# A change to a kernel

A Trainium2 kernel in Tile for eight cores. Each change is traced through the code before it is run; then its result is given, and at the end why.

## The inputs

From the reference program:

~~~python
D_MODEL = 2048
BATCH = 1
SEQ = 256
DEPTH = 2
HEAD_DIM = 128
Q_BLOCK = 128
NORM_EPS = 1e-6
FOX_HEADS = 8
FOX_W = FOX_HEADS * HEAD_DIM
DIFF_HEADS = 4
DIFF_V_DIM = 2 * HEAD_DIM
DIFF_QK_W = DIFF_HEADS * 2 * HEAD_DIM
DIFF_V_W = DIFF_HEADS * DIFF_V_DIM
MLA_HEADS = 8
MLA_Q_RANK = 512
MLA_KV_RANK = 512
MLA_NOPE = 128
MLA_ROPE = 64
MLA_V = 128
ROPE_THETA = 10000.0
MOBA_HEADS = 8
MOBA_W = MOBA_HEADS * HEAD_DIM
MOBA_BLOCK = 256
MOBA_TOPK = 3
MOBA_Q_CHUNK = 16
MEM_LEN = 256
XATTN_HEADS = 4
XATTN_DIM = 128
XATTN_W = XATTN_HEADS * XATTN_DIM
FFN_DIM = 4 * D_MODEL
AB_IN = 3 * FOX_W + FOX_HEADS + 2 * DIFF_QK_W + DIFF_V_W
AB_OUT = FOX_W + DIFF_V_W
CD_IN = MLA_Q_RANK + MLA_KV_RANK + MLA_ROPE + 3 * MOBA_W
CD_OUT = MLA_HEADS * MLA_V + MOBA_W
N_EVEN = (DEPTH + 1) // 2
N_ODD = DEPTH // 2
kernel_name = 'hybrid_fox_diff_mla_moba_trunk'
_drawn_inputs = setup_float32
def setup_float32(seed: int = 0) -> dict:
    key = jax.random.key(0)
    ks = jax.random.split(key, 20)
    nrm = lambda k, shp, sc: jax.random.normal(k, shp, jnp.float32) * sc
    gain = lambda k, shp: 1.0 + 0.02 * jax.random.normal(k, shp, jnp.float32)
    return {
        'x': nrm(ks[0], (BATCH, SEQ, D_MODEL), 1.0),
        'mem': nrm(ks[1], (BATCH, MEM_LEN, D_MODEL), 1.0),
        'mem_norm': gain(ks[2], (D_MODEL,)),
        'mem_wkv': nrm(ks[3], (D_MODEL, 2 * XATTN_W), D_MODEL ** -0.5),
        'norms': gain(ks[4], (DEPTH, 6, D_MODEL)),
        'xattn_wq': nrm(ks[5], (DEPTH, D_MODEL, XATTN_W), D_MODEL ** -0.5),
        'xattn_wo': nrm(ks[6], (DEPTH, XATTN_W, D_MODEL), XATTN_W ** -0.5),
        'ffn_w1': nrm(ks[7], (DEPTH, D_MODEL, FFN_DIM), D_MODEL ** -0.5),
        'ffn_w2': nrm(ks[8], (DEPTH, FFN_DIM, D_MODEL), FFN_DIM ** -0.5),
        'ab_w_in': nrm(ks[9], (N_EVEN, D_MODEL, AB_IN), D_MODEL ** -0.5),
        'ab_w_out': nrm(ks[10], (N_EVEN, AB_OUT, D_MODEL), AB_OUT ** -0.5),
        'fox_b_f': 2.0 + 0.1 * jax.random.normal(ks[11], (N_EVEN, FOX_HEADS), jnp.float32),
        'diff_lambda': nrm(ks[12], (N_EVEN, 4, HEAD_DIM), 0.1),
        'diff_subln': gain(ks[13], (N_EVEN, DIFF_V_DIM)),
        'cd_w_in': nrm(ks[14], (N_ODD, D_MODEL, CD_IN), D_MODEL ** -0.5),
        'cd_w_out': nrm(ks[15], (N_ODD, CD_OUT, D_MODEL), CD_OUT ** -0.5),
        'mla_q_norm': gain(ks[16], (N_ODD, MLA_Q_RANK)),
        'mla_kv_norm': gain(ks[17], (N_ODD, MLA_KV_RANK)),
        'mla_w_uq': nrm(ks[18], (N_ODD, MLA_Q_RANK, MLA_HEADS * (MLA_NOPE + MLA_ROPE)), MLA_Q_RANK ** -0.5),
        'mla_w_ukv': nrm(ks[19], (N_ODD, MLA_KV_RANK, MLA_HEADS * (MLA_NOPE + MLA_V)), MLA_KV_RANK ** -0.5),
    }
def setup_float32(seed=0):
    import zlib
    import numpy as np
    out = dict(_drawn_inputs(seed))
    spreads = {}
    factors = {'fox_b_f': 27.16, 'diff_subln': 4.027, 'mla_q_norm': 8.0, 'mla_kv_norm': 8.0}
    for name, (base, spread) in spreads.items():
        noise = np.random.default_rng([zlib.crc32(name.encode()), seed]).standard_normal(out[name].shape)
        drawn = base * np.exp(spread * noise) if base else spread * noise
        out[name] = __import__('jax').numpy.asarray(drawn.astype(out[name].dtype))
    for name, factor in factors.items():
        out[name] = (out[name] * factor).astype(out[name].dtype)
    return out
def setup_inputs():
    return {k: jnp.asarray(v).astype(jnp.bfloat16) for k, v in setup_float32(0).items()}
~~~

## The kernel

This version passes the check below. Parts that the changes do not touch are left out, as marked.

~~~python
import math
import ml_dtypes
import numpy as np
import concourse.bass as bass
from concourse import mybir
BF = mybir.dt.bfloat16
FH = mybir.dt.float16
F32 = mybir.dt.float32
ALU = mybir.AluOpType
AF = mybir.ActivationFunctionType
AX = mybir.AxisListType.X
EIGHT = ("core_a", "core_b", "hbm")
# ... lines 13 to 18 left out
CT = 128
NCH = 256 // CT
TS = CT // 8
# ... lines 22 to 28 left out
def _tables():
# ... lines 30 to 34 left out
    bias = np.zeros((8, 128, 768), np.float32)
# ... lines 36 to 50 left out
    eye = np.eye(128, dtype=np.float32)
    fold = np.tile(np.eye(64, dtype=np.float32), (2, 2))
# ... lines 53 to 56 left out
    rope = np.concatenate([cos, cos, -sin, sin], axis=0)
    tri = (np.arange(128)[:, None] <= np.arange(128)[None, :]).astype(np.float32)
    cf = np.concatenate([tri, rope], axis=1).astype(np.float32)
    return bias.reshape(1024, 768).astype(ml_dtypes.bfloat16), scal.reshape(1024, 32), cb, cf
def kernel(tc, ins, outs):
    nc = tc.nc
    V, S, G, T, D = nc.vector, nc.scalar, nc.gpsimd, nc.tensor, nc.sync
# ... lines 64 to 69 left out
    pid = D.partition_id()
    import contextlib
    with contextlib.ExitStack() as es:
# ... lines 73 to 75 left out
        kp = es.enter_context(tc.sbuf_pool(name="work", bufs=1))
        pp = es.enter_context(tc.psum_pool(name="psum", bufs=1))
        def mmps(shape, dtype=F32):
            return pp.tile(shape, dtype, name="mm", tag="mm", bufs=4)
        def chps(c, shape, dtype=F32):
# ... lines 81 to 88 stand in the diff
                    one.ins, chain[-depth].name,
                    mybir.DependencyInfo(mybir.DependencyClass.Sync, mybir.DependencyReason.DATA), reason="pace",
                )
            chain.append(one.ins)
        epsb = cp.tile([128, 1], F32, name="epsb")
# ... lines 94 to 98 left out
        D.dma_start(out=cb[:], in_=d_cb[:, :])
        ident, fold = cb[:, 0:128], cb[:, 128:256]
        def rows(name, src, tag):
            t = kp.tile([NCH * TS, 2048], BF, name=name, tag=tag)
            v = src.rearrange("(c q) d -> c q d", c=NCH)
# ... lines 104 to 114 stand in the diff
        c2048, c256, c512, ones = (consts[:, i, :] for i in range(4))
        onesf = cp.tile([128, 1], F32, name="onesf")
        V.memset(onesf[:], 1.0)
        identh = cp.tile([128, 128], FH, name="identh")
# ... lines 119 to 121 left out
        wqk = wp.tile([128, 16, 2, 256], BF, name="wqk0", tag="wa")
        wv = wp.tile([128, 16, 264], BF, name="wv0", tag="wb")
        for g in range(4):
            k = slice(4 * g, 4 * g + 4)
            wload(wqk[:, k, 0, :], wab[:, k, bass.ds(off, 256)])
            wload(wqk[:, k, 1, :], wab[:, k, bass.ds(off + 1024, 256)])
# ... lines 128 to 139 stand in the diff
        tb = cp.tile([128, 3, 256], BF, name="tb")
        D.dma_start(out=tb[:].rearrange("p a k -> p (a k)"), in_=d_bias[bass.ds(pid * 128, 128), :])
        sc = cp.tile([128, 32], F32, name="sc")
# ... lines 143 to 155 stand in the diff
            wxo.append(wp.tile([128, 4, 2048], BF, name=f"wxo{l}", tag="wy"))
            src = ins["xattn_wq"][l].rearrange("(j p) n -> p j n", p=128)
            for g in range(8):
                wload(wxq[l][:, 2 * g:2 * g + 2, :], src[:, 2 * g:2 * g + 2, :])
            for j in range(8):
                n = slice((j % 2) * 1024, (j % 2 + 1) * 1024)
                wload(wxo[l][:, j // 2, n], ins["xattn_wo"][l, (j // 2) * 128:(j // 2 + 1) * 128, n])
        def load_w1(l):
            t = wp.tile([128, 16, 1024], BF, name=f"w1_{l}", tag="w1")
            src = ins["ffn_w1"][l].rearrange("(j p) n -> p j n", p=128)
            for g in range(16):
                wload(t[:, g, :], src[:, g, :])
            w1.append(t)
        def load_w2(l):
            parts = [
                wp.tile([128, 4, 2048], BF, name=f"w2a{l}", tag=("wa", "wx")[l]),
                wp.tile([128, 2, 2048], BF, name=f"w2b{l}", tag="wb"),
                wp.tile([128, 2, 2048], BF, name=f"w2c{l}", tag="wc"),
            ]
            rows_ = [parts[0][:, k] for k in range(4)] + [t[:, k] for t in parts[1:] for k in range(2)]
            for g in range(16):
                n = slice((g % 2) * 1024, (g % 2 + 1) * 1024)
                wload(rows_[g // 2][:, n], ins["ffn_w2"][l, (g // 2) * 128:(g // 2 + 1) * 128, n])
            w2.append(rows_)
        gt = cp.tile([128, 218], BF, name="gt")
        def gains(i):
            p0 = mmps([128, 128], BF)
            T.transpose(p0[:], gr[i][:], ident)
            n = 128 if i == 0 else 90
            V.tensor_copy(gt[:, 128 * i:128 * i + n], p0[:, 0:n])
        def gcol(i):
            return gt[:, 16 * i:16 * i + 16].unsqueeze(2).to_broadcast([128, 16, TS])
        def rsq(dst, src, n, power=-0.5, bias=epsb):
            tmp = kp.tile([128, n], F32, name="lnt", tag=f"lnt{n}", bufs=2)
            S.activation(tmp[:], src, AF.Ln, bias=bias[:])
            S.activation(dst, tmp[:], AF.Exp, scale=power)
        def small(name, c, dtype=F32, bufs=1):
            return kp.tile([128, 16, TS], dtype, name=name, tag=f"{name}{c}", bufs=bufs)
# ... lines 194 to 205 stand in the diff
                st = t
            r = kp.tile([128, TS], F32, name="r", tag=f"r{c}", bufs=2)
            rsq(r[:], st[:], TS, bias=epsb if extra is None else zero)
            return r[:].unsqueeze(1).to_broadcast([128, 16, TS])
        H = [None] * NCH
        E4 = [None] * NCH
        def gained(c, gi):
            hg = small("hgh", c, FH)
            V.tensor_tensor(hg[:], H[c][:], gcol(gi), ALU.mult)
            return hg
# ... lines 216 to 236 stand in the diff
            H[c] = h
        count = [0] * NCH
        def exchange(c, dst, src, **pat):
            count[c] += 1
            with tc.collective(
                replica_groups=GROUPS, shared_outs=[dst], sems=1, stream=f"s{c}_{count[c] % 3}"
            ) as cc:
                inc = cc.remote_dma_broadcast_einops(dst, src, remote_sem=cc.sems[0], **pat)
                cc.wait_inc(cc.sems[0], inc, acquire=[dst])
        def send_u(c, u, tag="U"):
            t = kp.tile([128, 8, 16 * TS], FH, name="U", tag=f"{tag}{c}")
# ... lines 248 to 254 stand in the diff
            return t
        def project_out(c, w, X, nk, dtype=FH):
            yp = kp.tile([128, 8, 16, TS], dtype, name="yp", tag=f"yp{c}")
            for g in range(4):
# ... lines 259 to 266 stand in the diff
                else:
                    S.activation(dst, src, AF.Copy)
            R = kp.tile([128, 8, 16 * TS], dtype, name="R", tag=f"R{c}")
            exchange(c, R[:], yp[:].rearrange("p s j t -> p s (j t)"), rearrange="R P S F -> S P R F")
            return R
        def total(c, R):
# ... lines 273 to 304 stand in the diff
                for i, co in term:
# ... lines 306 to 375 stand in the diff
            for g in range(2):
# ... lines 377 to 388 stand in the diff
        gsub = cp.tile([128, 2], F32, name="gsub")
        coef = cp.tile([128, 2, 2], F32, name="coef")
        def setup_scalars():
            V.tensor_scalar(gsub[:], gt[:, 216:218], sc[:, 2:3], sc[:, 1:2], ALU.mult, ALU.add)
            lt = kp.tile([128, 2, 128], F32, name="lt", tag="bias0")
            lam4 = lamt[:].rearrange("p (a b d) -> p a b d", a=2, b=2)
            V.tensor_tensor(lt[:], lam4[:, :, 0, :], lam4[:, :, 1, :], ALU.mult)
            ls = cp.tile([128, 2], F32, name="ls")
            V.reduce_sum(ls[:], lt[:], axis=AX)
            le = cp.tile([128, 2], F32, name="le")
            S.activation(le[:], ls[:], AF.Exp)
            lam = cp.tile([128, 1], F32, name="lam")
            V.scalar_tensor_tensor(lam[:], le[:, 0:1], LAM_INIT, le[:, 1:2], ALU.add, ALU.subtract)
            V.scalar_tensor_tensor(
                coef[:].rearrange("p a b -> p (a b)"), sc[:, 8:12], lam[:], sc[:, 4:8], ALU.mult, ALU.add
# ... lines 404 to 417 stand in the diff
            az = kp.tile([CT, 8], F32, name="az", tag="az")
            V.scalar_tensor_tensor(az[:], z[:], -1.0, z[:], ALU.mult, ALU.max)
            ez = kp.tile([CT, 8], F32, name="ez", tag="ez")
# ... lines 421 to 425 left out
            V.scalar_tensor_tensor(lf[:], z[:], 0.0, lz[:], ALU.min, ALU.subtract)
            ll = kp.tile([CT, 2, 8], F32, name="ll", tag="ll")
            V.tensor_tensor(ll[:], sc[:CT, 12:28].rearrange("p (a b) -> p a b", a=2),
# ... lines 429 to 439 stand in the diff
                for i in range(2):
                    V.tensor_scalar(CUM[:, i, cs], cps[:, i, :], CUM[:, i, c * CT - 1:c * CT], None, ALU.add)
            nk = CT * (c + 1)
            bias = kp.tile([CT, 2, nk], F32, name="bias", tag=f"bias{c}")
            V.tensor_tensor(bias[:], CUM[:, :, 0:nk], tb[:CT, 0:1, 256 - nk:].to_broadcast([CT, 2, nk]), ALU.add)
            return bias
        def scores(c, parts, scales, bias):
            nk = CT * (c + 1)
# ... lines 448 to 455 stand in the diff
                for i in range(2):
                    V.scalar_tensor_tensor(sb[:, i, :], sp[:, i, :], scales[i], bias[:, i, :], ALU.mult, ALU.add)
            return sb
        def values(c, PT, v):
# ... lines 460 to 495 stand in the diff
            wload(wuq[:, :, 0:192], suq[:, :, bass.ds(pid * 192, 192)])
            wload(wuq[:, :, 192:224], suq[:, :, bass.ds(pid * 192 + 160, 32)])
# ... lines 498 to 505 stand in the diff
        KN = ap.tile([128, 256], FH, name="KN")
        QN = ap.tile([128, 2, 256], FH, name="QN")
        V1 = ap.tile([CT, NCH, 2, 128], FH, name="V1")
        gtf = cp.tile([128, 8], F32, name="gtf")
        wug = []
        def fold_gains():
            V.tensor_copy(gtf[:], gt[:, 208:216])
            t = wp.tile([128, 2, 4, 256], FH, name="wug", tag="wmk")
            wug.extend((t[:, 0], t[:, 1]))
# ... lines 515 to 579 stand in the diff
            sb = scores(c, [
# ... lines 581 to 647 stand in the diff
                for j in range(8):
                    T.transpose(px[:, j * 128:(j + 1) * 128], hb[:, 8 * g + j, :], ident)
                if g:
                    V.tensor_copy(tok[:, g * 1024:(g + 1) * 1024], px[:])
                else:
                    S.activation(tok[:, g * 1024:(g + 1) * 1024], px[:], AF.Copy)
# ... lines 654 to 656 stand in the diff
~~~

## The check

Each version is built for the chip and then run in the instruction-level simulator with its race detector on. The run must end, and the outputs must be finite and agree with the reference within bounds. A version can fail by a data race, a semaphore race, a deadlock, NaN or inf, wrong values, a read of memory that it has not written, or a refusal by the build. The simulator fills memory that was never written with NaN and refuses most reads of bytes that still belong to an earlier tile. Tile gives a tile its slot at its first write; tiles of one tag take their slots in the order in which the code first writes them, while other ready work may be reordered; a deadlock over slots is found when the kernel is built. The race detector takes semaphore waits and drains, with what follows from them, as order. Queue order serves between TensorE's matmuls and transposes, except in the row-tile case below; on another engine it does not order a compute instruction's write after an earlier compute instruction's read, whatever the distance. It also counts as data races, when nothing orders them, two engines on one PSUM bank and 32-partition quadrant, reads included; two matmuls from different row tiles of one tiling mode into one bank and quadrant; and two Pool instructions in which different Q7 cores both read or both write the same 16 partitions, the cores being counted from each operand's start partition. A wait on an engine's compute instruction covers its earlier compute instructions. Most reads of SBUF or PSUM bytes last written under another tensor's name are refused, padding included.

## Change 1, to the kernel above

~~~diff
--- before.py
+++ after.py
@@ -81,8 +81,37 @@
             return pp.tile(shape, dtype, name="ch", tag=f"ch{c}", bufs=2)
         def first_last(i, n):
             return dict(start=i == 0, stop=i == n - 1)
+        clock = [0.0]
+        def mm(o, lhsT, rhs, **flags):
+            n = math.prod(o.shape[1:])
+            clock[0] += max(0.027, n / 1950.0) * (4 if rhs.dtype == F32 else 1)
+            T.matmul(o, lhsT, rhs, **flags)
+        def chain_in(w):
+            return (0, clock[0] + w)
+        def bulk_in(w):
+            return (2, clock[0] + w)
+        done = set()
+        stage = [0] * (NCH + 1)
+        def interleave(threads):
+            state = [[(2, 0.0), n, t] for n, t in enumerate(threads)]
+            while state:
+                free = [x for x in state if not isinstance(x[0], str)]
+                for x in state:
+                    if isinstance(x[0], str) and x[0] in done:
+                        x[0] = (0, clock[0])
+                        free.append(x)
+                now = [x for x in free if x[0][1] <= clock[0]]
+                if now:
+                    x = min(now, key=lambda x: (x[0][0], stage[x[1]], x[1]))
+                else:
+                    x = min(free, key=lambda x: x[0][1])
+                    clock[0] = x[0][1]
+                try:
+                    x[0] = next(x[2])
+                except StopIteration:
+                    state.remove(x)
         chain = []
-        def wload(dst, src, depth=4):
+        def wload(dst, src, depth=3):
             one = D.dma_start(out=dst, in_=src)
             if len(chain) >= depth:
                 tc.add_manual_dep(
@@ -104,11 +133,17 @@
             for c in range(NCH):
                 D.dma_start(out=t[c * TS:(c + 1) * TS, :], in_=v[c, bass.ds(pid * TS, TS), :])
             return t
-        xr = rows("xr", ins["x"][0], "yp0")
+        xr = rows("xr", ins["x"][0], "R0")
+        memr = rows("memr", ins["mem"][0], "R1")
         gr = [kp.tile([128, 128], BF, name=f"gr{i}") for i in range(2)]
         nrows = ins["norms"].rearrange("l n (j p) -> (l n j) p", p=128)
         V.memset(gr[1][:], 0.0)
         D.dma_start(out=gr[0][:], in_=nrows[0:128, :])
+        D.dma_start(out=gr[1][0:64, :], in_=nrows[128:192, :])
+        D.dma_start(out=gr[1][64:80, :], in_=ins["mem_norm"].rearrange("(j p) -> j p", p=128))
+        D.dma_start(out=gr[1][80:84, :], in_=ins["mla_q_norm"].rearrange("a (j p) -> (a j) p", p=128))
+        D.dma_start(out=gr[1][84:88, :], in_=ins["mla_kv_norm"].rearrange("a (j p) -> (a j) p", p=128))
+        D.dma_start(out=gr[1][88:90, :], in_=ins["diff_subln"].rearrange("a (j p) -> (a j) p", p=128))
         consts = cp.tile([128, 4, 128], BF, name="consts")
         for i, v in enumerate((1 / 2048, 1 / 256, 1 / 512, 1.0)):
             V.memset(consts[:, i, :], v)
@@ -128,12 +163,6 @@
             wload(wv[:, k, 0:256], wab[:, k, bass.ds(off + 2048, 256)])
             if g == 0:
                 wload(wv[:, :, 256:264], wab[:, :, 3072:3080])
-                D.dma_start(out=gr[1][0:64, :], in_=nrows[128:192, :])
-                D.dma_start(out=gr[1][64:80, :], in_=ins["mem_norm"].rearrange("(j p) -> j p", p=128))
-                D.dma_start(out=gr[1][80:84, :], in_=ins["mla_q_norm"].rearrange("a (j p) -> (a j) p", p=128))
-                D.dma_start(out=gr[1][84:88, :], in_=ins["mla_kv_norm"].rearrange("a (j p) -> (a j) p", p=128))
-                D.dma_start(out=gr[1][88:90, :], in_=ins["diff_subln"].rearrange("a (j p) -> (a j) p", p=128))
-        memr = rows("memr", ins["mem"][0], "yp1")
         cf = cp.tile([128, 384], F32, name="cf")
         D.dma_start(out=cf[:], in_=d_cf[:, :])
         tri, rope = cf[:, 0:128], cf[:, 128:384]
@@ -143,13 +172,18 @@
         D.dma_start(out=sc[:], in_=d_scal[bass.ds(pid * 128, 128), :])
         bfb = cp.tile([128, 8], BF, name="bfb")
         D.dma_start(out=bfb[:], in_=ins["fox_b_f"][0:1, :].to_broadcast([128, 8]))
-        lamt = kp.tile([128, 512], BF, name="lamt", tag="sb")
+        lamt = kp.tile([128, 512], BF, name="lamt", tag="sb0")
         D.dma_start(out=lamt[:], in_=ins["diff_lambda"].rearrange("a f d -> a (f d)").to_broadcast([128, 512]))
         wo0 = wp.tile([128, 2, 2048], BF, name="wo0", tag="wout")
-        for j in range(2):
-            wload(wo0[:, j], ins["ab_w_out"][0, j * 128:(j + 1) * 128, :])
         wmk = wp.tile([128, 16, 128], BF, name="wmk")
-        wload(wmk[:], ins["mem_wkv"].rearrange("(j p) n -> p j n", p=128))
+        for g in range(4):
+            k = slice(4 * g, 4 * g + 4)
+            wload(wmk[:, k], ins["mem_wkv"].rearrange("(j p) n -> p j n", p=128)[:, k])
+        def load_wo(t, rows_):
+            for j in range(2):
+                for n in (slice(0, 1024), slice(1024, 2048)):
+                    wload(t[:, j, n], rows_(j)[:, n])
+        load_wo(wo0, lambda j: ins["ab_w_out"][0, j * 128:(j + 1) * 128, :])
         wxq, wxo, w1, w2 = [], [], [], []
         def load_x(l):
             wxq.append(wp.tile([128, 16, 512], BF, name=f"wxq{l}", tag=("wx", "wa")[l]))
@@ -194,12 +228,13 @@
         def meansq(c, src):
             sq = small("sq", c, BF)
             S.activation(sq[:], src, AF.Square)
+            yield chain_in(0.45)
             st = chps(c, [128, TS])
             for j in range(16):
-                T.matmul(st[:], c2048, sq[:, j, :], **first_last(j, 16))
+                mm(st[:], c2048, sq[:, j, :], **first_last(j, 16))
             return st
         def rinv(c, src, extra=None):
-            st = meansq(c, src)
+            st = yield from meansq(c, src)
             if extra is not None:
                 t = kp.tile([128, TS], F32, name="msx", tag=f"msx{c}")
                 V.tensor_tensor(t[:], st[:], extra[:], ALU.add)
@@ -216,21 +251,21 @@
         def norm(c, src, gi):
             hg = small("hg", c)
             V.tensor_tensor(hg[:], src, gcol(gi), ALU.mult)
-            r = rinv(c, src)
+            r = yield from rinv(c, src)
             u = small("u", c, FH, bufs=2)
             V.tensor_tensor(u[:], hg[:], r, ALU.mult)
             return u
         def eps_unscaled(c):
-            st = meansq(c, H[c][:])
+            st = yield from meansq(c, H[c][:])
             ms = kp.tile([128, TS], F32, name="ms", tag=f"ms{c}")
             V.tensor_scalar(ms[:], st[:], EPS, None, ALU.add)
             e4 = kp.tile([128, TS], F32, name="e4", tag=f"e4{c}")
             V.scalar_tensor_tensor(e4[:], ms[:], EPS, ms[:], ALU.mult, ALU.mult)
             return e4
         def update(c, y, gi, extra=None):
-            r = rinv(c, y, extra)
             yg = small("yg", c)
             V.tensor_tensor(yg[:], y, gcol(gi), ALU.mult)
+            r = yield from rinv(c, y, extra)
             V.tensor_tensor(yg[:], yg[:], r, ALU.mult)
             h = small("h", c, bufs=2)
             V.tensor_tensor(h[:], H[c][:], yg[:], ALU.add)
@@ -248,7 +283,7 @@
             exchange(c, t[:], u[:].rearrange("p j t -> p (j t)"), repeat="R p f -> S p R f")
             return t[:].rearrange("p r (j t) -> p j r t", t=TS)
         def contiguous(c, U):
-            t = kp.tile([128, 16, CT], FH, name="Uc", tag="Uc")
+            t = kp.tile([128, 16, CT], FH, name="Uc", tag=f"yp{c}")
             for g in range(4):
                 k = slice(4 * g, 4 * g + 4)
                 V.tensor_copy(t[:, k, :].rearrange("p j (r t) -> p j r t", t=TS), U[:, k])
@@ -259,8 +294,10 @@
                 y = mmps([128, 4, CT])
                 for j in range(4):
                     for k in range(nk):
-                        T.matmul(y[:, j, :], w[k][:, (4 * g + j) * 128:(4 * g + j + 1) * 128], X[:, k, :],
+                        mm(y[:, j, :], w[k][:, (4 * g + j) * 128:(4 * g + j + 1) * 128], X[:, k, :],
                                  **first_last(j * nk + k, 4 * nk))
+                    if nk == 8 or j == 3:
+                        yield bulk_in(0)
                 dst, src = yp[:, :, 4 * g:4 * g + 4, :], y[:].rearrange("p j (s t) -> p s j t", t=TS)
                 if g % 2:
                     V.tensor_copy(dst, src)
@@ -273,32 +310,31 @@
             eye = identh[:] if R.dtype == FH else ident
             y = chps(c, [128, 16, TS])
             for s in range(8):
-                T.matmul(y[:].rearrange("p j t -> p (j t)"), eye, R[:, s, :], **first_last(s, 8))
+                mm(y[:].rearrange("p j t -> p (j t)"), eye, R[:, s, :], **first_last(s, 8))
             return y[:]
         def own(t):
             ps = mmps([128, 16, NCH * TS])
             for j in range(16):
-                T.matmul(ps[:, j, :], t[:, j * 128:(j + 1) * 128], ident[0:NCH * TS, 0:NCH * TS], **first_last(j, 16))
+                mm(ps[:, j, :], t[:, j * 128:(j + 1) * 128], ident[0:NCH * TS, 0:NCH * TS], **first_last(j, 16))
             return [ps[:, :, c * TS:(c + 1) * TS] for c in range(NCH)]
         def softmax_pt(c, sb, np_, nk, kb, heads, coefs):
-            nm = kp.tile([128, heads], F32, name="nm", tag="nm", bufs=2)
+            nm = kp.tile([128, heads], F32, name="nm", tag=f"nm{c}")
             V.reduce_max(nm[:np_], sb, axis=AX, negate=True)
-            P = kp.tile([128, heads, nk], FH, name="P", tag="P", bufs=2)
-            sm = kp.tile([128, heads], F32, name="sm", tag="sm", bufs=2)
+            P = kp.tile([128, heads, nk], FH, name="P", tag=f"P{c}")
+            sm = kp.tile([128, heads], F32, name="sm", tag=f"sm{c}")
             for i in range(heads):
                 S.activation(P[:np_, i, :], sb[:, i, :], AF.Exp, bias=nm[:np_, i:i + 1], scale=1.0,
                              accum_out=sm[:np_, i:i + 1])
-            rs = kp.tile([128, heads], F32, name="rs", tag="rs", bufs=2)
+            rs = kp.tile([128, heads], F32, name="rs", tag=f"rs{c}")
             V.reciprocal(rs[:np_], sm[:np_])
-            dg = kp.tile([128, 4, 128], FH, name="dg", tag="dg", bufs=2)
+            dg = kp.tile([128, 4, 128], FH, name="dg", tag=f"dg{c}")
             if coefs is not None:
-                cc = kp.tile([128, 2, 2], F32, name="cc", tag="cc")
+                cc = kp.tile([128, 2, 2], F32, name="cc", tag=f"cc{c}")
                 V.tensor_tensor(cc[:np_], coefs[:np_], rs[:np_].unsqueeze(1).to_broadcast([np_, 2, 2]), ALU.mult)
                 terms = [[(0, cc[:np_, j, 0:1]), (1, cc[:np_, j, 1:2])] for j in range(2)]
             else:
                 terms = [[(i, rs[:np_, i:i + 1])] for i in range(heads)]
-            nt = nk // kb
-            pt = chps(c, [128, nt, len(terms), np_])
+            n_terms = sum(len(x) for x in terms)
             n = 0
             dgs = []
             for term in terms:
@@ -306,70 +342,58 @@
                     V.tensor_scalar(dg[:np_, n, :np_], identh[:np_, :np_], co, None, ALU.mult)
                     dgs.append((i, n))
                     n += 1
+            nt = nk // kb
+            yield chain_in(0.95 + heads * nk / 512 * 1.1 + 0.17 * n_terms)
+            pt = chps(c, [128, nt, len(terms), np_])
             per = len(terms[0])
             seq = [(t, j, q) for t in range(nt) for j in range(len(terms)) for q in range(per)]
             for x, (t, j, q) in enumerate(seq):
                 i, n = dgs[j * per + q]
-                T.matmul(pt[:kb, t, j, :], P[:np_, i, t * kb:(t + 1) * kb], dg[:np_, n, :np_], **first_last(x, len(seq)))
-            PT = kp.tile([128, nt, len(terms), np_], FH, name="PT", tag="PT", bufs=2)
+                mm(pt[:kb, t, j, :], P[:np_, i, t * kb:(t + 1) * kb], dg[:np_, n, :np_], **first_last(x, len(seq)))
+            PT = kp.tile([128, nt, len(terms), np_], FH, name="PT", tag=f"PT{c}")
             S.activation(PT[:kb], pt[:kb], AF.Copy)
+            yield chain_in(0.3 + nt * len(terms) * np_ / 1000)
             return PT
         memK = ap.tile([128, 8, 256], FH, name="memK")
         memV = ap.tile([128, 2, 4, 128], FH, name="memV")
         qz = [ap.tile([128, 640], FH, name=f"qz{c}") for c in range(NCH)]
         for t in qz:
             G.memset(t[:], 0.0)
-        def mem_kv(MU):
-            mk = kp.tile([128, 256], FH, name="mk")
-            kps = mmps([128, 256])
-            n = 0
-            for c in range(NCH):
-                for k in range(16):
-                    T.matmul(kps[:, c * CT:(c + 1) * CT], wmk[:, k, :], MU[c][:, k], **first_last(n, 16 * NCH))
-                    n += 1
-            V.tensor_copy(mk[:], kps[:])
-            exchange(0, memK[:], mk[:], repeat="R p f -> S p R f")
-        def mem_values():
-            for t in range(2):
-                vp = mmps([128, 4, 128], FH)
-                for i in range(4):
-                    T.transpose(vp[:, i, :], memK[:, 4 + i, t * 128:(t + 1) * 128], identh[:])
-                V.tensor_copy(memV[:, t], vp[:])
         def xattn(c, l):
             u = gained(c, 6 * l + 2)
-            r = rinv(c, H[c][:])
+            r = yield from rinv(c, H[c][:])
             qp = chps(c, [128, 4, TS])
             for i in range(4):
                 for k in range(16):
-                    T.matmul(qp[:, i, :], wxq[l][:, k, i * 128:(i + 1) * 128], u[:, k, :],
-                             **first_last(16 * i + k, 64))
+                    mm(qp[:, i, :], wxq[l][:, k, i * 128:(i + 1) * 128], u[:, k, :], **first_last(16 * i + k, 64))
             V.scalar_tensor_tensor(qz[c][:].rearrange("p (i x) -> p i x", i=4)[:, :, 0:TS], qp[:], SCALE,
                                    r[:, 0:4], ALU.mult, ALU.mult)
+            yield chain_in(0.4)
             sp = chps(c, [128, 256])
             for i in range(4):
-                T.matmul(sp[:], qz[c][:, i * 128:(i + 1) * 128], memK[:, i, :], **first_last(i, 4))
-            PT = softmax_pt(c, sp[:].unsqueeze(1), 128, 256, 128, 1, None)
+                mm(sp[:], qz[c][:, i * 128:(i + 1) * 128], memK[:, i, :], **first_last(i, 4))
+            PT = yield from softmax_pt(c, sp[:].unsqueeze(1), 128, 256, 128, 1, None)
             o = chps(c, [128, 4, TS])
             n = 0
             for i in range(4):
                 for t in range(2):
-                    T.matmul(o[:, i, :], memV[:, t, i, :], PT[:, t, 0, 32 * i:32 * i + TS], **first_last(n, 8))
+                    mm(o[:, i, :], memV[:, t, i, :], PT[:, t, 0, 32 * i:32 * i + TS], **first_last(n, 8))
                     n += 1
             ox = kp.tile([128, 4, TS], FH, name="ox", tag=f"ox{c}")
             V.tensor_copy(ox[:], o[:])
+            yield chain_in(0.4)
             y = chps(c, [128, 16, TS])
             for j in range(16):
                 for i in range(4):
-                    T.matmul(y[:, j, :], wxo[l][:, i, j * 128:(j + 1) * 128], ox[:, i, :], **first_last(4 * j + i, 64))
+                    mm(y[:, j, :], wxo[l][:, i, j * 128:(j + 1) * 128], ox[:, i, :], **first_last(4 * j + i, 64))
             return y[:]
         def middle(c, l, R):
-            with tc.high_priority():
-                return middle_(c, l, R)
-        def middle_(c, l, R):
-            update(c, total(c, R), 6 * l + 1)
-            update(c, xattn(c, l), 6 * l + 3)
+            yield from update(c, total(c, R), 6 * l + 1)
+            y = yield from xattn(c, l)
+            yield from update(c, y, 6 * l + 3)
             U = send_u(c, gained(c, 6 * l + 4))
-            E4[c] = eps_unscaled(c)
+            E4[c] = yield from eps_unscaled(c)
+            yield bulk_in(3.6)
             return U
         def ffn(c, l, U):
             hd = kp.tile([128, 8, CT], BF, name="hd", tag=f"hd{c}")
@@ -377,12 +401,16 @@
                 hp = mmps([128, 4, CT])
                 for m in range(4):
                     for k in range(16):
-                        T.matmul(hp[:, m, :], w1[l][:, k, (4 * g + m) * 128:(4 * g + m + 1) * 128], U[:, k],
+                        if k == 8:
+                            yield bulk_in(0)
+                        mm(hp[:, m, :], w1[l][:, k, (4 * g + m) * 128:(4 * g + m + 1) * 128], U[:, k],
                                  **first_last(16 * m + k, 64))
+                    yield bulk_in(0)
                 rl = kp.tile([128, 4, CT], FH, name="rl", tag="rl", bufs=2)
                 S.activation(rl[:], hp[:], AF.Relu)
                 V.tensor_tensor(hd[:, 4 * g:4 * g + 4, :], rl[:], rl[:], ALU.mult)
-            return project_out(c, w2[l], hd, 8, BF)
+            yield bulk_in(1.1)
+            return (yield from project_out(c, w2[l], hd, 8, BF))
         QK = ap.tile([128, 4, 256], FH, name="QK")
         VT = ap.tile([CT, NCH, 256], FH, name="VT")
         CUM = ap.tile([CT, 2, 256], F32, name="CUM")
@@ -404,14 +432,17 @@
             )
         def inproj0(c, U):
             cs = slice(c * CT, (c + 1) * CT)
+            yield (2, max(clock[0], 11.0))
             qk = mmps([128, 4, CT])
             vp = mmps([CT, 264])
             Uc = contiguous(c, U)
             for k in range(16):
+                if k % 4 == 0 and k:
+                    yield (2, max(clock[0], 11.0 + 2.35 * (k // 4)))
                 for m in range(4):
-                    T.matmul(qk[:, m, :], wqk[:, k, m // 2, (m % 2) * 128:(m % 2 + 1) * 128], U[:, k],
-                             **first_last(4 * k + m, 64))
-                T.matmul(vp[:], Uc[:, k, :], wv[:, k, :], **first_last(k, 16))
+                    mm(qk[:, m, :], wqk[:, k, m // 2, (m % 2) * 128:(m % 2 + 1) * 128], U[:, k],
+                       **first_last(4 * k + m, 64))
+                mm(vp[:], Uc[:, k, :], wv[:, k, :], **first_last(k, 16))
             S.activation(QK[:, :, cs], qk[:], AF.Copy)
             z = kp.tile([CT, 8], F32, name="z", tag="z", bufs=2)
             V.tensor_tensor(z[:], vp[:, 256:264], bfb[:CT], ALU.add)
@@ -429,11 +460,12 @@
                             lf[:].unsqueeze(1).to_broadcast([CT, 2, 8]), ALU.mult)
             l2 = kp.tile([CT, 2], F32, name="l2", tag="l2")
             V.reduce_sum(l2[:], ll[:], axis=AX)
-            LB = kp.tile([CT, 2, CT], F32, name="LB", tag="LB")
+            LB = kp.tile([CT, 2, CT], F32, name="LB", tag=f"LB{c}")
             V.tensor_copy(LB[:], l2[:].unsqueeze(2).to_broadcast([CT, 2, CT]))
+            yield chain_in(2.4)
             cps = chps(c, [CT, 2, CT])
             for i in range(2):
-                T.matmul(cps[:, i, :], LB[:, i, :], tri[:CT, :CT], **first_last(i, 2))
+                mm(cps[:, i, :], LB[:, i, :], tri[:CT, :CT], **first_last(i, 2))
             if c == 0:
                 V.tensor_copy(CUM[:, :, cs], cps[:])
             else:
@@ -448,8 +480,8 @@
             sp = chps(c, [CT, 2, nk])
             seq = [(i, q, k) for i, ps in enumerate(parts) for q, k in ps]
             for n, (i, q, k) in enumerate(seq):
-                T.matmul(sp[:, i, :], q, k, **first_last(n, len(seq)))
-            sb = kp.tile([CT, 2, nk], F32, name="sb", tag="sb")
+                mm(sp[:, i, :], q, k, **first_last(n, len(seq)))
+            sb = kp.tile([CT, 2, nk], F32, name="sb", tag=f"sb{c}")
             if scales[0] == scales[1]:
                 V.scalar_tensor_tensor(sb[:], sp[:], scales[0], bias, ALU.mult, ALU.add)
             else:
@@ -460,36 +492,41 @@
             o = chps(c, [128, 2, CT])
             seq = [(j, t) for j in range(2) for t in range(c + 1)]
             for n, (j, t) in enumerate(seq):
-                T.matmul(o[:, j, :], v(t, j), PT[:CT, t, j, :], **first_last(n, len(seq)))
+                mm(o[:, j, :], v(t, j), PT[:CT, t, j, :], **first_last(n, len(seq)))
             return o
         def attn0(c, bias):
             nk = CT * (c + 1)
             cs = slice(c * CT, (c + 1) * CT)
             sb = scores(c, [[(QK[:, i, cs], QK[:, 2 + i, 0:nk])] for i in range(2)], (SCALE, SCALE), bias[:])
-            PT = softmax_pt(c, sb[:], CT, nk, CT, 2, coef[:])
+            PT = yield from softmax_pt(c, sb[:], CT, nk, CT, 2, coef[:])
             o = values(c, PT, lambda t, j: VT[:, t, j * 128:(j + 1) * 128])
-            sq = kp.tile([128, 2, CT], BF, name="osq", tag="lsq")
+            sq = kp.tile([128, 2, CT], BF, name="osq", tag=f"bias{c}")
             S.activation(sq[:], o[:], AF.Square)
+            yield chain_in(0.45)
             st = chps(c, [128, CT])
             for j in range(2):
-                T.matmul(st[:], c256, sq[:, j, :], **first_last(j, 2))
+                mm(st[:], c256, sq[:, j, :], **first_last(j, 2))
             ro = kp.tile([128, CT], F32, name="ro", tag="ro")
             rsq(ro[:], st[:], CT, sc[:, 0:1])
             og = kp.tile([128, 2, CT], FH, name="og", tag=f"og{c}")
             for j in range(2):
                 V.scalar_tensor_tensor(og[:, j, :], o[:, j, :], gsub[:, j:j + 1], ro[:], ALU.mult, ALU.mult)
+            yield bulk_in(1.5)
             return og
         L1 = {}
         def load_mixer1():
             wcd = ins["cd_w_in"][0].rearrange("(j p) n -> p j n", p=128)
             wl = wp.tile([128, 16, 256], BF, name="wl", tag="wy")
             wm = wp.tile([128, 16, 3, 128], BF, name="wm", tag="wx")
-            wload(wl[:, :, 0:128], wcd[:, :, bass.ds(pid * 128, 128)])
+            quarters = [slice(4 * g, 4 * g + 4) for g in range(4)]
+            for k in quarters:
+                wload(wl[:, k, 0:128], wcd[:, k, bass.ds(pid * 128, 128)])
             wload(wl[:, :, 128:192], wcd[:, :, 1024:1088])
             wload(wl[:, :, 192:224], wcd[:, :, 1056:1088])
             wload(wl[:, :, 224:256], wcd[:, :, 1024:1056])
-            for i in range(3):
-                wload(wm[:, :, i, :], wcd[:, :, bass.ds(pid * 128 + 1088 + 1024 * i, 128)])
+            for k in quarters:
+                for i in range(3):
+                    wload(wm[:, k, i, :], wcd[:, k, bass.ds(pid * 128 + 1088 + 1024 * i, 128)])
             wuq = wp.tile([128, 4, 256], BF, name="wuq")
             wuk = wp.tile([128, 4, 256], BF, name="wuk")
             suq = ins["mla_w_uq"][0].rearrange("(j p) n -> p j n", p=128)
@@ -498,8 +535,7 @@
             wload(wuq[:, :, 224:256], suq[:, :, bass.ds(pid * 192 + 128, 32)])
             wload(wuk[:], ins["mla_w_ukv"][0].rearrange("(j p) n -> p j n", p=128)[:, :, bass.ds(pid * 256, 256)])
             wo1 = wp.tile([128, 2, 2048], BF, name="wo1", tag="wout")
-            for j in range(2):
-                wload(wo1[:, j], ins["cd_w_out"][0][bass.ds(pid * 128 + 1024 * j, 128), :])
+            load_wo(wo1, lambda j: ins["cd_w_out"][0][bass.ds(pid * 128 + 1024 * j, 128), :])
             L1.update(wl=wl, wm=wm, wuq=wuq, wuk=wuk, wo1=wo1)
         MQK = ap.tile([128, 2, 256], FH, name="MQK")
         KR = ap.tile([128, 256], FH, name="KR")
@@ -515,65 +551,73 @@
             for i, w in enumerate((L1["wuq"], L1["wuk"])):
                 for j in range(4):
                     V.tensor_scalar(wug[i][:, j, :], w[:, j, :], gtf[:, 4 * i + j:4 * i + j + 1], None, ALU.mult)
-        def latents(c, U):
+        def mixer_in(c, U):
             cs = slice(c * CT, (c + 1) * CT)
             lp = mmps([128, 2, CT])
+            Uc = contiguous(c, U)
             for m in range(2):
                 for k in range(16):
-                    T.matmul(lp[:, m, :], L1["wl"][:, k, m * 128:(m + 1) * 128], U[:, k], **first_last(16 * m + k, 32))
-            lg = kp.tile([128, CT], FH, name="lg", tag=f"lg{c}")
-            S.activation(lg[:], lp[:, 0, :], AF.Copy)
-            LAT = kp.tile([128, 8, CT], FH, name="LAT", tag=f"hd{c}")
-            exchange(c, LAT[:], lg[:], repeat="R p f -> S p R f")
-            kb = kp.tile([128, CT], FH, name="kb", tag="kb")
+                    if k == 8:
+                        yield bulk_in(0)
+                    mm(lp[:, m, :], L1["wl"][:, k, m * 128:(m + 1) * 128], U[:, k], **first_last(16 * m + k, 32))
+                if m == 0:
+                    lg = kp.tile([128, CT], FH, name="lg", tag=f"lg{c}")
+                    S.activation(lg[:], lp[:, 0, :], AF.Copy)
+                    LAT = kp.tile([128, 8, CT], FH, name="LAT", tag=f"hd{c}")
+                    exchange(c, LAT[:], lg[:], repeat="R p f -> S p R f")
+                yield bulk_in(0)
+            kb = kp.tile([128, CT], FH, name="kb", tag=f"kb{c}")
             V.tensor_tensor(kb[:], lp[:, 1, :], rope[:, cs], ALU.mult)
-            kr = chps(c, [128, CT])
-            T.matmul(kr[:], fold, kb[:], start=True, stop=True)
-            V.tensor_copy(KR[:, cs], kr[:])
-            return LAT
-        def moba_in(c, U):
-            cs = slice(c * CT, (c + 1) * CT)
             mq = mmps([128, 2, CT])
             vp = mmps([CT, 128])
-            Uc = contiguous(c, U)
             for k in range(16):
+                if k % 4 == 0:
+                    yield bulk_in(0)
                 for m in range(2):
-                    T.matmul(mq[:, m, :], L1["wm"][:, k, m, :], U[:, k], **first_last(2 * k + m, 32))
-                T.matmul(vp[:], Uc[:, k, :], L1["wm"][:, k, 2, :], **first_last(k, 16))
+                    mm(mq[:, m, :], L1["wm"][:, k, m, :], U[:, k], **first_last(2 * k + m, 32))
+                mm(vp[:], Uc[:, k, :], L1["wm"][:, k, 2, :], **first_last(k, 16))
+            kr = chps(c, [128, CT])
+            mm(kr[:], fold, kb[:], start=True, stop=True)
+            V.tensor_copy(KR[:, cs], kr[:])
             V.tensor_copy(MQK[:, :, cs], mq[:])
             S.activation(V1[:, c, 1, :], vp[:], AF.Copy)
+            yield chain_in(0.3)
+            return LAT
         def mla_up(c, LAT):
             cs = slice(c * CT, (c + 1) * CT)
-            sq = kp.tile([128, 8, CT], BF, name="lsq", tag="lsq")
-            sp = chps(c, [128, 2, CT])
+            sq = kp.tile([128, 8, CT], BF, name="lsq", tag=f"bias{c}")
             for i in range(2):
                 S.activation(sq[:, 4 * i:4 * i + 4, :], LAT[:, 4 * i:4 * i + 4, :], AF.Square)
-                for j in range(4):
-                    T.matmul(sp[:, i, :], c512, sq[:, 4 * i + j, :], **first_last(4 * i + j, 8))
-            ln = kp.tile([128, 2, CT], F32, name="lln", tag="lln")
-            S.activation(ln[:], sp[:], AF.Ln, bias=epsb[:])
-            rr = kp.tile([128, 2, CT], F32, name="lrr", tag="lrr")
-            S.activation(rr[:], ln[:], AF.Exp, scale=-0.5)
-            cps = chps(c, [CT, 1])
-            T.matmul(cps[:], rr[0:1, 1, :], onesf[0:1, 0:1], start=True, stop=True)
-            col = kp.tile([CT, 1], F32, name="lcol", tag="lcol")
-            V.tensor_copy(col[:], cps[:])
             up = mmps([128, 4, CT])
             vp = mmps([CT, 128])
             n = 0
             for k in range(4):
                 for m in range(2):
-                    T.matmul(up[:, m, :], wug[0][:, k, m * 128:(m + 1) * 128], LAT[:, k, :], **first_last(n, 12))
+                    mm(up[:, m, :], wug[0][:, k, m * 128:(m + 1) * 128], LAT[:, k, :], **first_last(n, 12))
                     n += 1
-                T.matmul(up[:, 2, :], wug[1][:, k, 0:128], LAT[:, 4 + k, :], **first_last(n, 12))
+                mm(up[:, 2, :], wug[1][:, k, 0:128], LAT[:, 4 + k, :], **first_last(n, 12))
                 n += 1
-                T.matmul(vp[:], LAT[:, 4 + k, :], wug[1][:, k, 128:256], **first_last(k, 4))
+                mm(vp[:], LAT[:, 4 + k, :], wug[1][:, k, 128:256], **first_last(k, 4))
+            yield chain_in(0.2)
+            sp = chps(c, [128, 2, CT])
+            for i in range(8):
+                mm(sp[:, i // 4, :], c512, sq[:, i, :], **first_last(i, 8))
+            ln = kp.tile([128, 2, CT], F32, name="lln", tag=f"sb{c}")
+            S.activation(ln[:], sp[:], AF.Ln, bias=epsb[:])
+            rr = kp.tile([128, 2, CT], F32, name="lrr", tag=f"lrr{c}")
+            S.activation(rr[:], ln[:], AF.Exp, scale=-0.5)
+            yield chain_in(1.0)
+            cps = chps(c, [CT, 1])
+            mm(cps[:], rr[0:1, 1, :], onesf[0:1, 0:1], start=True, stop=True)
+            col = kp.tile([CT, 1], F32, name="lcol", tag=f"lcol{c}")
+            V.tensor_copy(col[:], cps[:])
             rt = kp.tile([128, CT], F32, name="rt", tag="rt")
             V.tensor_tensor(rt[:], rr[:, 0, :], rope[:, cs], ALU.mult)
             V.tensor_tensor(QN[:, 0, cs], up[:, 0, :], rr[:, 0, :], ALU.mult)
             V.tensor_tensor(QN[:, 1, cs], up[:, 1, :], rt[:], ALU.mult)
             V.tensor_tensor(KN[:, cs], up[:, 2, :], rr[:, 1, :], ALU.mult)
             S.activation(V1[:, c, 0, :], vp[:], AF.Copy, scale=col[:])
+            yield chain_in(1.1)
         def attn1(c):
             nk = CT * (c + 1)
             cs = slice(c * CT, (c + 1) * CT)
@@ -581,67 +625,114 @@
                 [(QN[:, 0, cs], KN[:, 0:nk]), (QN[:, 1, cs], KR[:, 0:nk])],
                 [(MQK[:, 0, cs], MQK[:, 1, 0:nk])],
             ], (MLA_SCALE, SCALE), tb[:CT, 1:3, 256 - nk:])
-            PT = softmax_pt(c, sb[:], CT, nk, CT, 2, None)
+            PT = yield from softmax_pt(c, sb[:], CT, nk, CT, 2, None)
             o = values(c, PT, lambda t, j: V1[:, t, j, :])
             og = kp.tile([128, 2, CT], FH, name="og", tag=f"og{c}")
             V.tensor_copy(og[:], o[:])
+            yield bulk_in(0.55)
             return og
         chunks = range(NCH)
         load_x(0)
         load_w1(0)
         load_w2(0)
-        gains(0)
-        xp = own(xr)
-        U = []
-        for c in chunks:
+        xps = []
+        def memory():
+            while "x sent" not in done:
+                yield "x sent"
+            yield chain_in(0.3)
+            gains(1)
+            mp = own(memr)
+            MU = []
+            mh = [small("mh", c) for c in chunks]
+            for c in chunks:
+                V.tensor_copy(mh[c][:], mp[c])
+            for c in chunks:
+                MU.append((yield from norm(c, mh[c][:], 12)))
+            yield (1, 17.0)
+            MU = [send_u(c, MU[c], tag="R") for c in chunks]
+            while "kv0" not in done:
+                yield "kv0"
+            yield (1, clock[0])
+            mk = kp.tile([128, 256], FH, name="mk")
+            kps = mmps([128, 256])
+            n = 0
+            for c in range(NCH):
+                for k in range(16):
+                    mm(kps[:, c * CT:(c + 1) * CT], wmk[:, k, :], MU[c][:, k], **first_last(n, 16 * NCH))
+                    n += 1
+                yield (1, clock[0])
+            V.tensor_copy(mk[:], kps[:])
+            exchange(0, memK[:], mk[:], repeat="R p f -> S p R f")
+            done.add("mem sent")
+            yield (1, clock[0] + 6.0)
+            for t in range(2):
+                vp = mmps([128, 4, 128], FH)
+                for i in range(4):
+                    T.transpose(vp[:, i, :], memK[:, 4 + i, t * 128:(t + 1) * 128], identh[:])
+                V.tensor_copy(memV[:, t], vp[:])
+                yield (1, clock[0] + 0.2)
+            done.add("mem")
+        def trunk(c):
+            last = c == NCH - 1
+            if c == 0:
+                yield (0, 4.2)
+                gains(0)
+                xps.extend(own(xr))
+            else:
+                yield f"x{c - 1}"
             h = small("h", c, bufs=2)
-            V.tensor_copy(h[:], xp[c])
+            V.tensor_copy(h[:], xps[c])
             H[c] = h
-            U.append(send_u(c, norm(c, h[:], 0)))
-        gains(1)
-        setup_scalars()
-        mp = own(memr)
-        MU = []
-        for c in chunks:
-            mh = small("mh", c)
-            V.tensor_copy(mh[:], mp[c])
-            MU.append(send_u(c, norm(c, mh[:], 12), tag="R"))
-        bias = [inproj0(c, U[c]) for c in chunks]
-        mem_kv(MU)
-        R = []
-        for c in chunks:
-            with tc.high_priority():
-                og = attn0(c, bias[c])
-            R.append(project_out(c, [wo0[:, 0], wo0[:, 1]], og, 2))
-        mem_values()
-        U = [middle(c, 0, R[c]) for c in chunks]
-        load_mixer1()
-        R = [ffn(c, 0, U[c]) for c in chunks]
-        load_w1(1)
-        fold_gains()
-        LAT = []
-        U = []
-        for c in chunks:
-            with tc.high_priority():
-                update(c, total(c, R[c]), 5, E4[c])
-                U.append(send_u(c, norm(c, H[c][:], 6)))
-        for c in chunks:
-            LAT.append(latents(c, U[c]))
-            moba_in(c, U[c])
-        load_x(1)
-        load_w2(1)
-        R = []
-        for c in chunks:
-            with tc.high_priority():
-                mla_up(c, LAT[c])
-                og = attn1(c)
-            R.append(project_out(c, [L1["wo1"][:, 0], L1["wo1"][:, 1]], og, 2))
-        U = [middle(c, 1, R[c]) for c in chunks]
-        R = [ffn(c, 1, U[c]) for c in chunks]
-        for c in chunks:
-            update(c, total(c, R[c]), 11, E4[c])
-            hb = small("hb", c, BF, bufs=1)
+            done.add(f"x{c}")
+            U = send_u(c, (yield from norm(c, h[:], 0)))
+            if last:
+                done.add("x sent")
+            bias = yield from inproj0(c, U)
+            done.add(f"kv{c}")
+            if c:
+                yield f"kv{c - 1}"
+            if c == 0:
+                setup_scalars()
+            og = yield from attn0(c, bias)
+            R = yield from project_out(c, [wo0[:, 0], wo0[:, 1]], og, 2)
+            yield chain_in(4.5)
+            if "mem" not in done:
+                yield "mem"
+            U = yield from middle(c, 0, R)
+            if last:
+                load_mixer1()
+            stage[c] = 1
+            R = yield from ffn(c, 0, U)
+            stage[c] = 2
+            if last:
+                load_w1(1)
+            yield chain_in(4.2)
+            yield from update(c, total(c, R), 5, E4[c])
+            U = send_u(c, (yield from norm(c, H[c][:], 6)))
+            yield bulk_in(4.4)
+            if c == 0:
+                fold_gains()
+            LAT = yield from mixer_in(c, U)
+            done.add(f"in{c}")
+            if last:
+                load_x(1)
+                load_w2(1)
+            yield from mla_up(c, LAT)
+            done.add(f"up{c}")
+            if c:
+                yield f"up{c - 1}"
+            og = yield from attn1(c)
+            R = yield from project_out(c, [L1["wo1"][:, 0], L1["wo1"][:, 1]], og, 2)
+            yield chain_in(4.2)
+            U = yield from middle(c, 1, R)
+            stage[c] = 3
+            R = yield from ffn(c, 1, U)
+            stage[c] = 4
+            yield chain_in(4.2)
+            yield from update(c, total(c, R), 11, E4[c])
+            hb = small("hb", c, BF)
             V.tensor_copy(hb[:], H[c][:])
+            yield chain_in(1.0)
             tok = kp.tile([TS, 2048], BF, name="tok", tag=f"yp{c}")
             for g in range(2):
                 px = mmps([TS, 1024], BF)
@@ -654,3 +745,6 @@
             ot = kp.tile([CT, 2048], BF, name="ot", tag=f"R{c}")
             exchange(c, ot[:], tok[:], repeat="R p f -> S (R p) f")
             D.dma_start(out=out[0, c * CT:(c + 1) * CT, :], in_=ot[:])
+            yield bulk_in(0)
+        with tc.manual_schedule(engines={mybir.EngineType.PE, mybir.EngineType.DVE, mybir.EngineType.Activation}):
+            interleave([trunk(0), trunk(1), memory()])
~~~

### Trace

1. Hunks, in order.
   - Helpers: `mm`, `chain_in`, `bulk_in`, `interleave`; `wload` depth 4 to 3.
   - `xr`/`memr` move from tags `yp0`/`yp1` to `R0`/`R1`; the `gr[1]` loads move earlier.
   - `lamt` moves from tag `sb` to `sb0`; `wmk` and `wo0` loads are split.
   - `meansq`, `rinv`, `norm`, `update`, `eps_unscaled` become generators; `yg` is computed before `rinv`.
   - `Uc` takes tag `yp{c}`; `project_out` yields while holding an `mm` bank.
   - `softmax_pt` tags become per-chunk; `pt` is allocated later.
   - `mem_kv` and `mem_values` move into the thread `memory`; `xattn`, `middle`, `ffn` yield.
   - `inproj0` yields holding two `mm` banks; `LB` gets a per-chunk tag.
   - `scores`: `sb` takes tag `sb{c}`. `attn0`: `osq` takes tag `bias{c}`.
   - `latents` and `moba_in` merge into `mixer_in`; `mla_up` is reordered, with `lsq` on `bias{c}` and `lln` on `sb{c}`.
   - The main body becomes `trunk(0)`, `trunk(1)`, `memory()` under `tc.manual_schedule` for PE, DVE and Activation; `setup_scalars()` moves into `trunk(0)` after `inproj0`.

2. Start of `interleave`. Thread 0 yields `(0, 4.2)`, thread 1 yields `"x0"`, memory yields `"x sent"`. The clock jumps to 4.2; `own(xr)` issues 16 matmuls of 32 columns at 0.027, giving about 4.63. Thread 0 yields at about 5.08 in `meansq`. Thread 1 wakes on `x0` and does the same. Both send, and both yield `(2, 11.0)`. Memory then runs `gains(1)`, `own(memr)` and two norms until about 8, and yields `(1, 17.0)`.

3. Does the memory norm overlap a trunk norm on tag `hg{c}`, which has one slot and is held over the yield in `rinv`? Thread 0 reaches its send at about 5.5 and thread 1 at about 5.95. Memory starts only after `done.add("x sent")`, so both trunk `hg` tiles have had their last read. The overlap does not occur.

4. PSUM count. `mm` has 4 slots and `ch0`, `ch1` have 2 each, 8 banks in all. `inproj0` holds `qk` and `vp` per thread, so 4 when both trunks are inside. A fifth `mm` tile from memory would block. Memory's `own` and `gains` end at about 6.7, before 11; at 17 it only runs `send_u`, then yields `"kv0"`, which thread 0 posts after its own `qk` and `vp` are used. Four slots suffice there.

5. `ch{c}` tiles held over a yield. `total` returns `y`; `update` reads it in the `yg` product and in `Square` before the yield in `meansq`. In `attn0`, `o` is held over one yield, then `st` takes the second slot. Two slots cover this, since memory's own `ch` use is over by then.

6. `R{c}`. Sequence: `xr`/`memr`, then `MU` with `tag="R"`, then `R` of `project_out`. `own(xr)` and `own(memr)` precede the `MU` sends. The `kps` matmuls that read `MU` run at priority 1, ahead of the priority-2 `project_out`, so `R` finds its slot released.

7. Now the moved `setup_scalars()`. In `trunk(0)` the order is `bias = yield from inproj0(c, U)`, then `done.add`, then `setup_scalars()`, then `attn0(c, bias)`. `inproj0` ends with `bias = kp.tile([CT, 2, nk], F32, name="bias", tag=f"bias{c}")` and a `V.tensor_tensor(bias[:], ...)`. For c = 0 this tile occupies tag `bias0`, nk = 128, and the pool is `bufs=1`, so it holds the only slot.

8. `setup_scalars` then runs `lt = kp.tile([128, 2, 128], F32, name="lt", tag="bias0")` and writes it with `V.tensor_tensor(lt[:], lam4[:, :, 0, :], lam4[:, :, 1, :], ALU.mult)`. That is the second first-write on `bias0`. It needs `bias` of chunk 0 released. Is `bias` finished by then? Its reader is `scores` in `attn0`: `V.scalar_tensor_tensor(sb[:], sp[:], scales[0], bias, ALU.mult, ALU.add)`, traced after `setup_scalars`. It is still live.

9. Follow the wait. The `lt` write, on DVE, waits for the `bias` release; the release waits for the `sb` write in `scores`, also on DVE and later in the code. The body is under `tc.manual_schedule` with DVE named; if that keeps code order, DVE stops at the `lt` write and never reaches `scores`.

10. Could the scheduler escape by putting `scores` ahead of `lt`? `sb` now has `tag=f"sb{c}"`, thus `sb0` for c = 0. The preceding tile on that one-slot tag is `lamt`, now `tag="sb0"`, written by its DMA at the start. Its reader is the very `lt` product, through `lam4 = lamt[:].rearrange(...)`. So `sb` cannot take its slot until `lt` has been written, and `lt` cannot be written until `sb` has read `bias`. The cycle is `lt` → `bias` release → `sb` write → `lamt` release → `lt`. No reordering breaks it.

11. In the earlier code, `setup_scalars()` preceded `bias = [inproj0(c, U[c]) for c in chunks]`. `lt` took `bias0` first, read `lamt`, and both were released before `scores`. The move is what reverses the sharing on `bias0`.

12. Remaining places. `osq` on `bias{c}` follows the `bias` read in `scores`; `lsq` and `lln` come in the same thread after the earlier tiles' last reads. `Uc` on `yp{c}` is last read by the `vp` matmuls before the same thread's `project_out`. `rt`, `ro`, `z` and `l2` have no yield between write and last read. Nothing earlier than step 10 turned up.

13. Weighing. The slot cycle of steps 7 to 10 is certain on every schedule and independent of data. Slot deadlocks are found when the kernel is built, so it precedes any race or value. The forecast is a deadlock over tags `bias0` and `sb0`, at the `lt` write of `setup_scalars`.

Verdict before the run: it deadlocks (chance of passing: 3 in 100).

### Result

The version deadlocked.

~~~text
concourse.bass_interp.DeadlockException: Deadlock detected!
Tile lt_648 (needed by I-649, InstTensorTensor from kernel.py::423) is waiting for a slot of tag 'bias0' of pool 'work' (bufs=1); all of that tag's slots are held by bias_645.
Tile R_2117 (needed by I-2118, InstRemoteDMABroadcastHostgenTriggerAnt from kernel.py::276) is waiting for a slot of tag 'R1' of pool 'work' (bufs=1); all of that tag's slots are held by R_893.
Tile wl_1519 (needed by I-1521, InstDMACopy from kernel.py::115) is waiting for a slot of tag 'wy' of pool 'wts' (bufs=1); all of that tag's slots are held by wxo0_196.
If the tiles on a line above must be live at the same time, raise bufs= for their tag or give some of them another tag.
Core 0, ins I-651, InstTensorReduce from kernel.py::425 deadlocked waiting for instruction I-649, InstTensorTensor from kernel.py::423 to complete in instruction I-651
Core 0, ins I-653, InstActivation from kernel.py::427 deadlocked waiting for instruction I-651, InstTensorReduce from kernel.py::425 to complete in instruction I-653
Core 0, ins I-655, InstTensorScalarPtr from kernel.py::429 deadlocked waiting for instruction I-653, InstActivation from kernel.py::427 to complete in instruction I-655
Core 0, ins I-655, InstTensorScalarPtr from kernel.py::429 deadlocked waiting for instruction I-651, InstTensorReduce from kernel.py::425 to start in instruction I-655
Core 0, ins I-656, InstTensorScalarPtr from kernel.py::430 deadlocked waiting for instruction I-655, InstTensorScalarPtr from kernel.py::429 to complete in instruction I-656
Core 0, ins I-661, InstTensorScalarPtr from kernel.py::486 deadlocked waiting for instruction I-656, InstTensorScalarPtr from kernel.py::430 to start in instruction I-661
Core 0, ins I-663, InstTensorReduce from kernel.py::322 deadlocked waiting for instruction I-661, InstTensorScalarPtr from kernel.py::486 to complete in instruction I-663
[cut]
~~~

## Trying a fix

Steps 7 to 10 found it: lt_648, needed by I-649 on line 423, waits for tag 'bias0', held by bias_645, chunk 0's bias. The R1 and wy waits follow. Tag 'bias1' suits lt: chunk 1 writes it later, and setup_scalars() must stay behind gains(1).

~~~diff
--- before.py
+++ after.py
@@ -419,5 +419,5 @@
         def setup_scalars():
             V.tensor_scalar(gsub[:], gt[:, 216:218], sc[:, 2:3], sc[:, 1:2], ALU.mult, ALU.add)
-            lt = kp.tile([128, 2, 128], F32, name="lt", tag="bias0")
+            lt = kp.tile([128, 2, 128], F32, name="lt", tag="bias1")
             lam4 = lamt[:].rearrange("p (a b d) -> p a b d", a=2, b=2)
             V.tensor_tensor(lt[:], lam4[:, :, 0, :], lam4[:, :, 1, :], ALU.mult)
~~~

Thread 0 leaves chain_in(2.4) before thread 1 and writes lt without a further yield, so lt is the first tile on bias1 and its reduce_sum precedes chunk 1's bias. Then lamt frees sb0 for scores. lt takes 1024 bytes in a slot of 2048, so space is unchanged. The R1 and wy waits need only reads traced earlier. The main risk is a race that the deadlock hid. Chance of passing: 84 in 100.

The patched version stopped with an error in the simulator.

~~~text
concourse.bass_interp.WorkerFailure: Worker process crashed during simulation: 1 (exit code 1), 2 (exit code 1), 3 (exit code 1), 5 (exit code 1), 6 (exit code 1), 7 (exit code 1), 8 (exit code 1)
Worker 1 raised RuntimeError: Attempt to read from psum tensor mm_2149 but that data is in the middle of an accumulation group.
(The other workers' errors are in this exception's `raised`, and on stderr.)
~~~

### A second try, on top of the first

The slot deadlock is gone: its cause was right, and it hid a second fault. The new message refuses a read of mm_2149 within an open accumulation group. It names no line; by its number, after R_2117, the tile is likely lp of mixer_in. There first_last(16 * m + k, 32) starts one group at m = 0, k = 0 and stops it only at m = 1, k = 15. The change put S.activation(lg[:], lp[:, 0, :], AF.Copy) under if m == 0, after 16 of the 32 matmuls, whereas other printed readers of a shared group come after its last matmul. The repair must close the first half before lg reads it, keeping the early send: one group of 16 per m. The second start clears the bank's bits, not its data, and the first half is complete.

~~~diff
--- before.py
+++ after.py
@@ -560,5 +560,5 @@
                     if k == 8:
                         yield bulk_in(0)
-                    mm(lp[:, m, :], L1["wl"][:, k, m * 128:(m + 1) * 128], U[:, k], **first_last(16 * m + k, 32))
+                    mm(lp[:, m, :], L1["wl"][:, k, m * 128:(m + 1) * 128], U[:, k], **first_last(k, 16))
                 if m == 0:
                     lg = kp.tile([128, CT], FH, name="lg", tag=f"lg{c}")
~~~

Each half of lp now has its own start and stop, so lg reads a finished group, and kb reads lp[:, 1, :] after the second stop. Tile orders the second half's matmuls behind the ScalarE read in the same bank. No tile, yield or slot moves, and mm still peaks at four tiles. What remains open is a later fault in mla_up, the layer 1 part or the output exchange that this stop hid. Chance of passing: 84 in 100.

The patched version passed the check.

The run confirms both patches together (not run on a chip): the slot cycle is gone, and `lp` was the tile read in mid-group, as the try held likely. The first is a cure. The second only quiets the check: the first half's sums were already complete when `lg` read them, and the same matmuls and reads follow in the same order with the same sums. The early send stays. What is given up is slight: chunk 1's `bias` now waits for the reader of `lt`. No other printed place needs mending.

## Why change 1 failed

The rule, from the code and the messages, is that a one-slot tag's later tile needs the earlier tile's last read to come without it. Before the change `setup_scalars()` ran ahead of `inproj0`.

The second rule is the simulator's, for matmuls issued as in this kernel: the bytes of a PSUM tile are read only after the `stop` of their group. In `latents` both halves of `lp` were finished before `lg` read the first. The Trainium skill's PSUM page says that hardware allows a synchronised read in mid-group.

On a chip. The build stops while the instructions are being ordered, so no program exists and nothing reaches a chip.

The trace in hindsight. Steps 7 to 9 decided the deadlock: `bias` takes the sole `bias0` slot, then `lt` asks for it before `scores` has read `bias`, and the manual schedule keeps `scores` behind `lt` on the DVE.

Step 9 rested on a condition, that the manual schedule keeps code order on the DVE; the listed waits agree with it, since the `scores` instruction waits for one of `setup_scalars` to start. The `sb0` leg of step 10 follows from the code, but the message lists no `sb` tile waiting. In the patched version `sb` still waits for `lamt`, but `lt` no longer waits for `bias`, so that leg closes no loop.

The trace missed the second fault. Step 1 lists the merge into `mixer_in` and step 4 counts banks, but no step asks whether `lp` is read inside its accumulation group. Step 4's release of the `inproj0` bank `vp` rests partly on left-out lines. The passing run of the patched version bears out that the places of steps 3, 5, 6 and 12 raise no fault.

To carry over. When a setup call is moved behind code that fills a borrowed one-slot tag, list that tag's tiles in their new first-write order and check that each earlier tile's last read can come before the next tile's first write, without waiting for it through other tiles or through an order that the schedule keeps. Check the tags of the moved call's inputs in the same way. When a read of a PSUM tile is moved earlier, check that the `stop` of its accumulation group comes before it, since the simulator can refuse the read otherwise, as it did here.
